# A change to a kernel

A Trainium2 kernel in Tile. Each change is traced through the code before it is run; then its result is given, and at the end why.

## The reference

~~~python
import math
import jax, jax.numpy as jnp
from jax import lax
import numpy as np
D_MODEL = 2048
BATCH = 1
SEQ = 512
DEPTH = 1
CHUNK = 64
Q_BLOCK = 128
EPS = 1e-6
SB_HEADS = 8
SB_HEAD_DIM = 128
SB_WIDTH = SB_HEADS * SB_HEAD_DIM
MLA_HEADS = 8
MLA_NOPE_DIM = 128
MLA_ROPE_DIM = 64
MLA_QK_DIM = MLA_NOPE_DIM + MLA_ROPE_DIM
MLA_V_DIM = 128
MLA_WIDTH = MLA_HEADS * MLA_V_DIM
Q_LORA_RANK = 512
KV_LORA_RANK = 256
ROPE_THETA = 10000.0
D_MIX = SB_WIDTH + MLA_WIDTH
IN_SPLITS = (SB_WIDTH, SB_WIDTH, SB_WIDTH, SB_WIDTH,
             Q_LORA_RANK, KV_LORA_RANK, MLA_ROPE_DIM, MLA_WIDTH)
D_IN = sum(IN_SPLITS)
kernel_name = 'hybrid_stickbreak_mla_block'
def rms_norm(x, w):
    xf = x.astype(jnp.float32)
    y = xf * lax.rsqrt(jnp.mean(xf * xf, axis=-1, keepdims=True) + EPS)
    return (y * w.astype(jnp.float32)).astype(x.dtype)
def rope_tables(positions):
    inv_freq = ROPE_THETA ** (-jnp.arange(0, MLA_ROPE_DIM, 2, dtype=jnp.float32) / MLA_ROPE_DIM)
    ang = positions.astype(jnp.float32)[..., None] * inv_freq
    return jnp.cos(ang), jnp.sin(ang)
def apply_rope(x, cos, sin):
    x1, x2 = jnp.split(x.astype(jnp.float32), 2, axis=-1)
    out = jnp.concatenate([x1 * cos - x2 * sin, x2 * cos + x1 * sin], axis=-1)
    return out.astype(x.dtype)
def to_heads(t, n_heads):
    b, s, _ = t.shape
    return t.reshape(b, s, n_heads, -1).transpose(0, 2, 1, 3)
def from_heads(t):
    b, h, s, d = t.shape
    return t.transpose(0, 2, 1, 3).reshape(b, s, h * d)
def stick_breaking_attention(q, k, v):
    seq, d = q.shape[2], q.shape[3]
    scale = 1.0 / math.sqrt(d)
    outs = []
    for b0 in range(0, seq, Q_BLOCK):
        kl = b0 + Q_BLOCK
        z = jnp.einsum('bhqd,bhkd->bhqk', q[:, :, b0:kl], k[:, :, :kl]).astype(jnp.float32) * scale
        t_idx = b0 + jnp.arange(Q_BLOCK)[:, None]
        s_idx = jnp.arange(kl)[None, :]
        before = s_idx < t_idx
        log_keep = jnp.where(before, jax.nn.log_sigmoid(-z), 0.0)
        later = lax.cumsum(log_keep, axis=3, reverse=True) - log_keep
        a = jnp.where(before, jnp.exp(jax.nn.log_sigmoid(z) + later), 0.0)
        outs.append(jnp.einsum('bhqk,bhkd->bhqd', a.astype(v.dtype), v[:, :, :kl]))
    return jnp.concatenate(outs, axis=2)
def chunk_causal_softmax_attention(q, k, v):
    seq, d = q.shape[2], q.shape[3]
    scale = 1.0 / math.sqrt(d)
    outs = []
    for b0 in range(0, seq, Q_BLOCK):
        kl = b0 + Q_BLOCK
        s_ = jnp.einsum('bhqd,bhkd->bhqk', q[:, :, b0:kl], k[:, :, :kl]).astype(jnp.float32) * scale
        t_chunk = (b0 + jnp.arange(Q_BLOCK))[:, None] // CHUNK
        s_chunk = jnp.arange(kl)[None, :] // CHUNK
        s_ = jnp.where(s_chunk <= t_chunk, s_, -jnp.inf)
        p = jax.nn.softmax(s_, axis=-1)
        outs.append(jnp.einsum('bhqk,bhkd->bhqd', p.astype(v.dtype), v[:, :, :kl]))
    return jnp.concatenate(outs, axis=2)
def hybrid_layer(x, cos, sin, pre_norm_w, w_in, q_norm_w, w_q_up, kv_norm_w, w_kv_up, w_out, post_norm_w):
    b, s, _ = x.shape
    h = rms_norm(x, pre_norm_w)
    proj = h @ w_in
    split_pts = tuple(int(i) for i in np.cumsum(IN_SPLITS)[:-1])
    sb_q, sb_k, sb_v, sb_gate, c_q, c_kv, k_rope, mla_gate = jnp.split(proj, split_pts, axis=-1)
    o_a = from_heads(stick_breaking_attention(to_heads(sb_q, SB_HEADS),
                                              to_heads(sb_k, SB_HEADS),
                                              to_heads(sb_v, SB_HEADS)))
    q_full = (rms_norm(c_q, q_norm_w) @ w_q_up).reshape(b, s, MLA_HEADS, MLA_QK_DIM)
    q_nope, q_rot = jnp.split(q_full, [MLA_NOPE_DIM], axis=-1)
    q_rot = apply_rope(q_rot, cos[:, :, None, :], sin[:, :, None, :])
    kv = (rms_norm(c_kv, kv_norm_w) @ w_kv_up).reshape(b, s, MLA_HEADS, MLA_NOPE_DIM + MLA_V_DIM)
    k_nope, v_mla = jnp.split(kv, [MLA_NOPE_DIM], axis=-1)
    k_rot = apply_rope(k_rope, cos, sin)
    k_rot = jnp.broadcast_to(k_rot[:, :, None, :], (b, s, MLA_HEADS, MLA_ROPE_DIM))
    q_mla = jnp.concatenate([q_nope, q_rot], axis=-1).transpose(0, 2, 1, 3)
    k_mla = jnp.concatenate([k_nope, k_rot], axis=-1).transpose(0, 2, 1, 3)
    o_b = from_heads(chunk_causal_softmax_attention(q_mla, k_mla, v_mla.transpose(0, 2, 1, 3)))
    mixed = jnp.concatenate([o_a * jax.nn.silu(sb_gate), o_b * jax.nn.silu(mla_gate)], axis=-1)
    y = mixed @ w_out
    return x + rms_norm(y, post_norm_w)
def setup_inputs(seed: int = 0) -> dict:
    key = jax.random.key(seed)
    ks = jax.random.split(key, 12)
    f32 = jnp.float32
    x = jax.random.normal(ks[0], (BATCH, SEQ, D_MODEL), f32)
    positions = jnp.broadcast_to(jnp.arange(SEQ, dtype=jnp.int32)[None, :], (BATCH, SEQ))
    pre_norm_w = 1.0 + 0.05 * jax.random.normal(ks[1], (DEPTH, D_MODEL), f32)
    w_in = jax.random.normal(ks[2], (DEPTH, D_MODEL, D_IN), f32) * D_MODEL ** -0.5
    q_norm_w = 1.0 + 0.05 * jax.random.normal(ks[3], (DEPTH, Q_LORA_RANK), f32)
    w_q_up = jax.random.normal(ks[4], (DEPTH, Q_LORA_RANK, MLA_HEADS * MLA_QK_DIM), f32) * Q_LORA_RANK ** -0.5
    kv_norm_w = 1.0 + 0.05 * jax.random.normal(ks[5], (DEPTH, KV_LORA_RANK), f32)
    w_kv_up = jax.random.normal(ks[6], (DEPTH, KV_LORA_RANK, MLA_HEADS * (MLA_NOPE_DIM + MLA_V_DIM)), f32) * KV_LORA_RANK ** -0.5
    w_out = jax.random.normal(ks[7], (DEPTH, D_MIX, D_MODEL), f32) * D_MIX ** -0.5
    post_norm_w = 1.0 + 0.05 * jax.random.normal(ks[8], (DEPTH, D_MODEL), f32)
    return {'x': x, 'positions': positions, 'pre_norm_w': pre_norm_w, 'w_in': w_in,
            'q_norm_w': q_norm_w, 'w_q_up': w_q_up, 'kv_norm_w': kv_norm_w, 'w_kv_up': w_kv_up,
            'w_out': w_out, 'post_norm_w': post_norm_w}
def reference(x, positions, pre_norm_w, w_in, q_norm_w, w_q_up, kv_norm_w, w_kv_up, w_out, post_norm_w):
    cos, sin = rope_tables(positions)
    for i in range(DEPTH):
        x = hybrid_layer(x, cos, sin, pre_norm_w[i], w_in[i], q_norm_w[i], w_q_up[i],
                         kv_norm_w[i], w_kv_up[i], w_out[i], post_norm_w[i])
    return x
_drawn_inputs = setup_inputs
def setup_inputs(seed=0):
    import zlib
    import numpy as np
    out = dict(_drawn_inputs(seed))
    spreads = {}
    factors = {'q_norm_w': 8.0, 'kv_norm_w': 5.421}
    for name, (base, spread) in spreads.items():
        noise = np.random.default_rng([zlib.crc32(name.encode()), seed]).standard_normal(out[name].shape)
        drawn = base * np.exp(spread * noise) if base else spread * noise
        out[name] = __import__('jax').numpy.asarray(drawn.astype(out[name].dtype))
    for name, factor in factors.items():
        out[name] = (out[name] * factor).astype(out[name].dtype)
    return out
~~~

## The kernel

This version passes the check below.

~~~python
import math
from contextlib import ExitStack
import numpy as np
import concourse.bass as bass
import concourse.tile as tile
from concourse import mybir
from concourse._compat import with_exitstack
F32 = mybir.dt.float32
F32R = mybir.dt.float32r
BF16 = mybir.dt.bfloat16
I32 = mybir.dt.int32
AF = mybir.ActivationFunctionType
ALU = mybir.AluOpType
AX = mybir.AxisListType
PSUM = bass.MemoryType.PSUM
P = 128
S = 512
D = 2048
NK = D // P
NB = S // P
H = 8
EPS = 1e-6
NEG = -1.0e30
SB_SCALE = 1.0 / math.sqrt(128.0)
MLA_SCALE = 1.0 / math.sqrt(192.0)
MAGIC = 12582912.0
TWO_PI = 2.0 * math.pi
SIN_MAX = 3.1415925
SLOTS = {"g": 48, "q4": 4, "row": 6, "tr": 4, "t": 4, "gt": 2, "mv": 4, "qrt": 8}
N_RAW = 4
N_WARM = 10
N_HI = 3
def _bits(v, n):
    m, e = math.frexp(v)
    return math.ldexp(float(round(math.ldexp(m, n))), e - n)
def _parts(v, widths):
    out = []
    for n in widths:
        c = _bits(v, n)
        out.append(c)
        v -= c
    out.append(v)
    return out
@with_exitstack
def block(ctx: ExitStack, tc: tile.TileContext, a: dict):
    nc = tc.nc
    act, dve, pool, pe = nc.scalar, nc.vector, nc.gpsimd, nc.tensor
    const = ctx.enter_context(tc.tile_pool(name="const", bufs=1))
    gen = ctx.enter_context(tc.tile_pool(name="gen", bufs=1))
    dram = ctx.enter_context(tc.tile_pool(name="dram", bufs=1, space=bass.MemoryType.DRAM))
    ring = ctx.enter_context(tc.tile_pool(name="ring", bufs=N_RAW))
    tiny = ctx.enter_context(tc.tile_pool(name="tiny", bufs=16))
    psum = ctx.enter_context(tc.tile_pool(name="psum", bufs=4, space=PSUM))
    def g(name, dt=F32, tag="g"):
        return gen.tile([P, S], dt, tag=tag, name=name, bufs=SLOTS[tag])
    def bank(name, dt=F32):
        return psum.tile([P, S], dt, tag="ps", name=name, bufs=4)
    def zbank(name, dt=F32):
        return psum.tile([P, S], dt, tag="z", name=name, bufs=2)
    def tbank(name, dt=F32):
        return psum.tile([P, S], dt, tag="t", name=name, bufs=2)
    def sm(name):
        return g(name, tag="row")[:, :P]
    def tn(name, n=1):
        return tiny.tile([P, n], F32, tag="tiny", name=name)
    def load(out, in_):
        tc.keep_in_program_order(nc.sync.dma_start(out=out, in_=in_))
    def tokens(t, b):
        return t[:, b * P:(b + 1) * P]
    def split(hi, lo, src, scale=None, pin=False):
        if scale is None:
            i = act.copy(out=hi, in_=src)
            j = dve.tensor_tensor(out=lo, in0=src, in1=hi.bitcast(F32), op=ALU.subtract)
            if pin:
                tc.keep_in_program_order(i)
                tc.keep_in_program_order(j)
        else:
            act.activation(out=hi, in_=src, func=AF.Copy, scale=scale)
            dve.scalar_tensor_tensor(out=lo, in0=src, scalar=scale, in1=hi.bitcast(F32), op0=ALU.mult, op1=ALU.subtract)
    def weights(src, n):
        raw = ring.tile([P, 1024], F32, tag="raw", name="raw", bufs=N_RAW)
        load(out=raw[:, :n], in_=src)
        hi = ring.tile([P, 1024], F32R, tag="whi", name="whi", bufs=N_HI)
        lo = ring.tile([P, 1024], F32R, tag="wlo", name="wlo", bufs=N_HI)
        split(hi[:, :n], lo[:, :n], raw[:, :n])
        return hi, lo
    def small_weights(src, n, pin=False):
        raw = ring.tile([P, 768], F32, tag="mraw", name="mraw", bufs=1)
        pool.dma_start(out=raw[:, :n], in_=src)
        hi = ring.tile([P, 768], F32R, tag="mhi", name="mhi", bufs=1)
        lo = ring.tile([P, 768], F32R, tag="mlo", name="mlo", bufs=1)
        split(hi[:, :n], lo[:, :n], raw[:, :n], pin=pin)
        return hi, lo
    def mm(out, lhsT, rhs, start, stop, **kw):
        tc.keep_in_program_order(pe.matmul(out=out, lhsT=lhsT, rhs=rhs, start=start, stop=stop, **kw))
    def transpose(out, in_, identity):
        tc.keep_in_program_order(pe.transpose(out, in_, identity))
    def mm3(out, sth, stl, mvh, mvl, first, last, **kw):
        mm(out, sth, mvh, first, False, **kw)
        mm(out, sth, mvl, False, False, **kw)
        mm(out, stl, mvh, False, last, **kw)
    pre_w = const.tile([P, NK], F32, name="pre_w")
    nc.scalar.dma_start(out=pre_w, in_=a["pre_w"])
    mhalf = const.tile([P, NB], F32, name="mhalf")
    pool.memset(mhalf, -0.5)
    zero = const.tile([P, 1], F32, name="zero")
    pool.memset(zero, 0.0)
    warm = tn("warm")
    act.activation(out=warm, in_=zero, func=AF.Square)
    ones = const.tile([P, P], F32, name="ones")
    pool.memset(ones, 1.0)
    ident = const.tile([P, P], F32, name="ident")
    pool.affine_select(out=ident, in_=ones, compare_op=ALU.is_equal, fill=0.0, base=0, pattern=[[-1, P]], channel_multiplier=1)
    ident_r = const.tile([P, P], F32R, name="ident_r")
    zeros = sm("zeros")
    pool.memset(zeros, 0.0)
    m_sb = const.tile([P, P], F32, name="m_sb")
    pool.affine_select(out=m_sb, in_=zeros, compare_op=ALU.is_gt, fill=NEG, base=0, pattern=[[-1, P]], channel_multiplier=1)
    rstd_bc = const.tile([P, S], F32, name="rstd_bc")
    def rms_factor(name, ss, n, cols):
        m = tn(name + "_m", cols)
        dve.tensor_scalar(out=m, in0=ss, scalar1=1.0 / n, scalar2=EPS, op0=ALU.mult, op1=ALU.add)
        r = const.tile([P, cols], F32, name=name)
        pool.tensor_tensor(out=r, in0=m, in1=mhalf[:, :cols], op=ALU.pow)
        return r
    idle = g("idle", BF16)
    dve.memset(idle, 0.0)
    wb = zbank("warm_ps")
    for _ in range(N_WARM):
        mm(wb, idle[:, :P], idle, True, True)
    hh, hl = [], []
    ssx = const.tile([P, NB, 4], F32, name="ssx")
    x_pieces = [(b, i) for b in range(NB) for i in range(4)]
    def load_h(k, cuts=(slice(0, S),)):
        xk = g(f"xt{k}")
        hi, lo = g(f"hh{k}", F32R), g(f"hl{k}", F32R)
        hh.append(hi)
        hl.append(lo)
        for c in cuts:
            load(out=xk[:, c], in_=a["xt"][k][:, c])
            split(hi[:, c], lo[:, c], xk[:, c], scale=pre_w[:, k:k + 1])
            yield
    def square_x(n):
        for b, i in x_pieces[:n]:
            xx = g(f"xs{b}_{i}")
            load(out=xx, in_=a["x"][b * P:(b + 1) * P, i * S:(i + 1) * S])
            act.activation(out=xx, in_=xx, func=AF.Square, accum_out=ssx[:, b, i:i + 1])
        del x_pieces[:n]
    def group_proj(src, width, banks, first=False):
        cuts = [(0, 1), (1, 2)] if first else [(0, 2)]
        cuts += [(k, k + 2) for k in range(2, NK, 2)]
        for k0, k1 in cuts:
            parts = []
            if first:
                parts = [load_h(k, (slice(0, 256), slice(256, S)) if k == 0 else (slice(0, S),)) for k in range(k0, k1)]
                for p_ in parts:
                    next(p_)
            i, o = k0 // 2, (k0 % 2) * width
            wh, wl = weights(src[i, :, o:o + (k1 - k0) * width], (k1 - k0) * width)
            for p_ in parts:
                next(p_, None)
            for k in range(k0, k1):
                c = slice((k - k0) * width, (k - k0 + 1) * width)
                if first and k == 0:
                    for st, mv in ((hh, wh), (hl, wh), (hh, wl)):
                        for b in range(NB):
                            mm(banks[b][:, :width], tokens(st[k], b), mv[:, c], st is hh and mv is wh, False)
                    continue
                for b in range(NB):
                    mm3(banks[b][:, :width], tokens(hh[k], b), tokens(hl[k], b), wh[:, c], wl[:, c], k == 0, k == NK - 1)
                    yield
            if first and k0 >= 4:
                square_x(3)
    def column_proj(t, out):
        for half in range(2):
            wh, wl = weights(a["w_t"][t, half], 1024)
            for j in range(8):
                k = half * 8 + j
                c = slice(j * P, (j + 1) * P)
                mm3(out, wh[:, c], wl[:, c], hh[k], hl[k], k == 0, k == NK - 1)
                yield
    cq_banks = [zbank("cq") for _ in range(2)] + [tbank("cq") for _ in range(2)]
    for _ in group_proj(a["w_cq"], 512, cq_banks, first=True):
        pass
    pos_i = tiny.tile([P, NB], I32, tag="tinyi", name="pos_i", bufs=1)
    pool.dma_start(out=pos_i, in_=a["pos"])
    pos = tn("pos", NB)
    tc.keep_in_program_order(dve.tensor_copy(out=pos, in_=pos_i))
    freq = sm("freq")[:, :32]
    pool.dma_start(out=freq, in_=a["freq"])
    ang = sm("ang")
    for b in range(NB):
        tc.keep_in_program_order(dve.tensor_scalar(out=ang[:, b * 32:(b + 1) * 32], in0=freq, scalar1=pos[:, b:b + 1], scalar2=None, op0=ALU.mult))
    def rounded(src, scale, name):
        t = sm(name)
        dve.tensor_scalar(out=t, in0=src, scalar1=scale, scalar2=MAGIC, op0=ALU.mult, op1=ALU.add)
        dve.tensor_scalar(out=t, in0=t, scalar1=-MAGIC, scalar2=None, op0=ALU.add)
        return t
    def fma(out, x, c, y):
        dve.scalar_tensor_tensor(out=out, in0=x, scalar=c, in1=y, op0=ALU.mult, op1=ALU.add)
    def turns(n, unit, name):
        c1, c2, c3 = _parts(math.fmod(unit / TWO_PI, 1.0), (12, 12))
        t = sm(name)
        dve.tensor_scalar(out=t, in0=n, scalar1=c1, scalar2=None, op0=ALU.mult)
        w = rounded(t, 1.0, name + "w")
        dve.tensor_tensor(out=t, in0=t, in1=w, op=ALU.subtract)
        fma(t, n, c2, t)
        fma(t, n, c3, t)
        return t
    def reduced(r, name):
        w = rounded(r, 1.0 / TWO_PI, name)
        for p_ in _parts(TWO_PI, (12, 12)):
            fma(r, w, -p_, r)
    big = rounded(ang, 2.0 ** -20, "big")
    fma(ang, big, -2.0 ** 20, ang)
    f1 = turns(big, 2.0 ** 20, "f1")
    mid = rounded(ang, 2.0 ** -8, "mid")
    fma(ang, mid, -2.0 ** 8, ang)
    f2 = turns(mid, 2.0 ** 8, "f2")
    dve.tensor_tensor(out=f1, in0=f1, in1=f2, op=ALU.add)
    reduced(ang, "w1")
    fma(ang, f1, TWO_PI, ang)
    reduced(ang, "w2")
    dve.tensor_scalar(out=ang, in0=ang, scalar1=SIN_MAX, scalar2=-SIN_MAX, op0=ALU.min, op1=ALU.max)
    sin = sm("sin")
    tc.keep_in_program_order(act.activation(out=sin, in_=ang, func=AF.Sin))
    neg = sm("neg")
    dve.tensor_scalar(out=neg, in0=ang, scalar1=-1.0, scalar2=None, op0=ALU.mult)
    dve.tensor_tensor(out=ang, in0=ang, in1=neg, op=ALU.max)
    dve.tensor_scalar(out=ang, in0=ang, scalar1=-1.0, scalar2=math.pi / 2, op0=ALU.mult, op1=ALU.add)
    cos = sm("cos")
    act.activation(out=cos, in_=ang, func=AF.Sin)
    tabs = {}
    for nm, s in (("k", 1.0), ("q", MLA_SCALE)):
        ct = const.tile([P, NB, 2, 32], F32, name="cos_" + nm)
        st = const.tile([P, NB, 2, 32], F32, name="sin_" + nm)
        cv, sv = cos.rearrange("p (b f) -> p b f", b=NB), sin.rearrange("p (b f) -> p b f", b=NB)
        for half in range(2):
            dve.tensor_scalar(out=ct[:, :, half, :], in0=cv, scalar1=s, scalar2=None, op0=ALU.mult)
            dve.tensor_scalar(out=st[:, :, half, :], in0=sv, scalar1=s if half else -s, scalar2=None, op0=ALU.mult)
        tabs[nm] = (ct, st)
    ss = const.tile([P, NB], F32, name="ss")
    dve.tensor_reduce(out=ss, in_=ssx, axis=AX.X, op=ALU.add)
    rstd = rms_factor("rstd", ss, D, NB)
    rq_pos = const.tile([P, NB], F32, name="rq_pos")
    dve.tensor_scalar(out=rq_pos, in0=rstd, scalar1=SB_SCALE, scalar2=None, op0=ALU.mult)
    rq_neg = const.tile([P, NB], F32, name="rq_neg")
    dve.tensor_scalar(out=rq_neg, in0=rstd, scalar1=-SB_SCALE, scalar2=None, op0=ALU.mult)
    dve.tensor_copy(out=ident_r, in_=ident)
    q_w = const.tile([P, 4], F32, name="q_w")
    pool.dma_start(out=q_w, in_=a["q_w"])
    kv_w = const.tile([P, 2], F32, name="kv_w")
    pool.dma_start(out=kv_w, in_=a["kv_w"])
    def latent(banks, n, width, name):
        ssl = const.tile([P, NB], F32, name=name + "ss")
        cs = []
        for b in range(NB):
            c = g(f"{name}{b}")
            dve.tensor_scalar(out=c[:, :width], in0=banks[b][:, :width], scalar1=rstd[:, b:b + 1], scalar2=None, op0=ALU.mult)
            junk = g("junk", tag="tr")
            act.activation(out=junk[:, :n], in_=c[:, :n], func=AF.Square, accum_out=ssl[:, b:b + 1])
            cs.append(c)
        return cs, ssl
    def latent_scale(cs, r, n):
        for b in range(NB):
            dve.tensor_scalar(out=cs[b][:, :n], in0=cs[b][:, :n], scalar1=r[:, b:b + 1], scalar2=None, op0=ALU.mult)
    def latent_t(cs, c, new_bank, w, name):
        tp = new_bank("tpc")
        for b in range(NB):
            transpose(tokens(tp, b), cs[b][:, c * P:(c + 1) * P], ident)
        hi, lo = g(f"{name}h{c}", F32R), g(f"{name}l{c}", F32R)
        split(hi, lo, tp, scale=w[:, c:c + 1])
        return hi, lo
    done = {}
    def gate(t, name):
        ps = bank("gps")
        yield from column_proj(t, ps)
        gr = g(name, tag="gt")
        dve.tensor_tensor(out=gr, in0=ps, in1=rstd_bc, op=ALU.mult)
        sg = g("sg", tag="tr")
        act.activation(out=sg, in_=gr, func=AF.Sigmoid)
        dve.tensor_tensor(out=gr, in0=gr, in1=sg, op=ALU.mult)
        return gr
    def sb_values(grp):
        banks = [bank(f"v{grp}_{b}") for b in range(NB)]
        yield from group_proj(a["w_v"][grp], S, banks)
        out = []
        for b in range(NB):
            hi, lo = g(f"vh{grp}_{b}", F32R), g(f"vl{grp}_{b}", F32R)
            split(hi, lo, banks[b], scale=rstd[:, b:b + 1])
            out.append((hi, lo))
        return out
    def sb_queries(h):
        ps = bank("qp")
        yield from column_proj(h * 3, ps)
        qh, ql = g("qh", F32R, "q4"), g("ql", F32R, "q4")
        split(qh, ql, ps)
        return qh, ql
    def sb_keys(h):
        ps = bank("kp")
        yield from column_proj(h * 3 + 1, ps)
        kr = g("kr", tag="tr")
        dve.tensor_tensor(out=kr, in0=ps, in1=rstd_bc, op=ALU.mult)
        kh, kl = g("kh", F32R, "q4"), g("kl", F32R, "q4")
        split(kh, kl, kr)
        return kh, kl
    ssy = [const.tile([P, 5], F32, name=f"ssy{b}") for b in range(NB)]
    ypw = [{} for _ in range(NB)]
    y_tags = iter(["q4"] * 4 + ["row"] * 6 + ["gt"] * 2 + ["g"] * 4)
    def square_sum(b, ps, junk):
        n = pieces[b]
        pieces[b] += 1
        act.activation(out=junk, in_=ps, func=AF.Square, scale=1.0 / math.sqrt(D), accum_out=ssy[b][:, n:n + 1])
    pieces = [0] * NB
    def out_piece(b, at, ps, pw, junk=None):
        w = ps.shape[1]
        square_sum(b, ps, (zbank("junk") if junk is None else junk)[:, :w])
        y = g(f"y{b}", tag=next(y_tags))[:, :w]
        dve.tensor_tensor(out=y, in0=ps, in1=pw, op=ALU.mult)
        ypw[b][at] = y
    def sum_piece(b, at, ps, u, pw, junk):
        w = ps.shape[1]
        y = g(f"y{b}", tag=next(y_tags))[:, :w]
        dve.tensor_tensor(out=y, in0=ps, in1=u, op=ALU.add)
        square_sum(b, y, junk[:, :w])
        dve.tensor_tensor(out=y, in0=y, in1=pw, op=ALU.mult)
        ypw[b][at] = y
    def post_weight(gi, tag="tr"):
        pw = g("pw", tag=tag)
        load(out=pw, in_=a["post_w"][0:1, gi * S:(gi + 1) * S].broadcast_to([P, S]))
        return pw
    HALF = S // 2
    w_sums = [[dram.tile([4, P, 1024], F32, name=f"w_sums{u}_{n}") for n in range(4)] for u in range(2)]
    a_sums = [(dram.tile([P, S], F32, name=f"s12_{j}"), dram.tile([P, HALF], F32, name=f"s4_{j}")) for j in range(H)]
    w_parts = {}
    def load_weight_parts(u, j):
        i, c = j // 2, slice((j % 2) * S, (j % 2 + 1) * S)
        w_parts[u, j] = []
        for gi, k in ((0, 0), (1, 0), (1, 4), (0, 4)):
            t = g("wsum", tag="qrt")
            tc.keep_in_program_order(pool.dma_start(out=t, in_=a["w_o"][2 * u + gi, k + i][:, c]))
            w_parts[u, j].append(t)
    def weight_sums(u, j):
        i, c = j // 2, slice((j % 2) * S, (j % 2 + 1) * S)
        b11, b12, b22, b21 = w_parts.pop((u, j))
        for n, (out, x, y) in ((0, (b11, b12, b11)), (2, (b12, b22, b12)), (1, (b22, b22, b11)), (3, (b21, b21, b22))):
            tc.keep_in_program_order(dve.tensor_tensor(out=out, in0=x, in1=y, op=ALU.subtract))
            tc.keep_in_program_order(pool.dma_start(out=w_sums[u][n][i][:, c], in_=out))
    def from_dram(src, w=S):
        t = g("mx", tag="mv")[:, :w]
        pool.dma_start(out=t, in_=src)
        return t
    def head_sums(h, x, y):
        t, s4 = g("st", tag="mv"), g("st4", tag="mv")[:, :HALF]
        s1, s2 = t[:, :HALF], t[:, HALF:]
        dve.tensor_tensor(out=s1, in0=x[:, HALF:], in1=y[:, HALF:], op=ALU.add)
        dve.tensor_tensor(out=s2, in0=s1, in1=x[:, :HALF], op=ALU.subtract)
        dve.tensor_tensor(out=s4, in0=y[:, :HALF], in1=s2, op=ALU.subtract)
        pool.dma_start(out=a_sums[h][0], in_=t)
        pool.dma_start(out=a_sums[h][1], in_=s4)
    k1, s12, k2, s4s = [], [], [], []
    def latent_parts(js, tag, steps=2):
        xs = []
        for j in js:
            x = from_dram(mixed[H + j])
            xs.append(x)
        for x in xs:
            fill(steps)
            tc.keep_in_program_order(dve.tensor_tensor(out=x[:, HALF:], in0=x[:, :HALF], in1=x[:, HALF:], op=ALU.subtract))
            hi, lo = g("k1h", F32R, tag), g("k1l", F32R, tag)
            split(hi, lo, x, pin=True)
            k1.append((hi, lo))
    def other_parts():
        srcs = [(a_sums[j][0], S) for j in range(H)] + [(a_sums[j][1], HALF) for j in range(H)] + [(mixed[j], S) for j in range(H)]
        ahead = [from_dram(*srcs[n]) for n in range(3)]
        for n in range(3 * H):
            x = ahead.pop(0)
            if H <= n < 2 * H:
                hl4 = g("s4", F32R)
                split(hl4[:, :HALF], hl4[:, HALF:], x, pin=True)
                s4s.append(hl4)
            else:
                hi, lo = g("kh", F32R), g("kl", F32R)
                split(hi, lo, x, pin=True)
                (s12 if n < H else k2).append((hi, lo))
            if n + 3 < 3 * H:
                ahead.append(from_dram(*srcs[n + 3]))
            if n < H or n >= 2 * H or n % 2:
                yield
    kept = []
    def keep_weights():
        def loaded(j):
            t = g("wk", tag="mv")
            load(out=t, in_=a["w_o"][2, 4 + j // 2][:, (j % 2) * S:(j % 2 + 1) * S])
            return t
        raws = [loaded(0), loaded(1)]
        for j in range(8):
            if j + 2 < 8:
                raws.append(loaded(j + 2))
            tag = ("qrt", "g")[j % 2]
            hi, lo = g("woh", F32R, tag), g("wol", F32R, tag)
            split(hi, lo, raws.pop(0), pin=True)
            kept.append((hi, lo))
            yield
    x_rows = {}
    def load_x(b0):
        for b in (b0, b0 + 1):
            x_rows[b] = []
            for i in range(4):
                xr = g("xr")
                load(out=xr, in_=a["x"][b * P:(b + 1) * P, i * S:(i + 1) * S])
                x_rows[b].append(xr)
                if i % 2:
                    yield
    def factor(which, j, r):
        lo_, hi_ = slice(r * P, (r + 1) * P), slice(HALF + r * P, HALF + (r + 1) * P)
        if which == "S4":
            return s4s[j][:, lo_], s4s[j][:, hi_]
        of, c = {"A11": (k1, lo_), "S3": (k1, hi_), "S1": (s12, lo_), "S2": (s12, hi_), "A12": (k2, lo_), "A22": (k2, hi_)}[which]
        return of[j][0][:, c], of[j][1][:, c]
    def product(banks, which, srcs, start, stop, beside=iter(())):
        for i in range(4):
            wh, wl = weights(srcs[i], 1024)
            next(beside, None)
            for j in (2 * i, 2 * i + 1):
                s_ = slice((j % 2) * S, (j % 2 + 1) * S)
                for r in range(2):
                    mm3(banks[r], *factor(which, j, r), wh[:, s_], wl[:, s_], start and j == 0, stop and j == 7,
                        skip_group_check=True)
                    yield
    def out_columns(u):
        w11, w21, w22 = ([a["w_o"][2 * u + gi, k + i] for i in range(4)] for gi, k in ((0, 0), (0, 4), (1, 4)))
        t1, t2, t3, t4 = w_sums[u]
        at = (2 * u * S, (2 * u + 1) * S)
        parts = other_parts() if u == 0 else iter(())
        x = [bank("sx") for _ in range(2)]
        yield from product(x, "A11", w11, True, False, parts)
        s1 = [g("s1", tag="t") for _ in range(2)]
        s15 = [g("s15", tag="t") for _ in range(2)]
        for r in range(2):
            act.copy(out=s1[r], in_=x[r])
        v = [bank("sv") for _ in range(2)]
        yield from product(v, "S3", t3, True, False, parts)
        z = [zbank("sz") for _ in range(2)]
        beside = parts if u == 0 else keep_weights()
        yield from product(z, "S1", t1, True, True, beside)
        for r in range(2):
            dve.tensor_tensor(out=s15[r], in0=z[r], in1=s1[r], op=ALU.add)
        y = [tbank("sy") for _ in range(2)]
        yield from product(y, "S2", t2, True, True, beside)
        for r in range(2):
            dve.tensor_tensor(out=s1[r], in0=y[r], in1=s1[r], op=ALU.add)
            dve.tensor_tensor(out=s15[r], in0=y[r], in1=s15[r], op=ALU.add)
        pws = [post_weight(2 * u), post_weight(2 * u + 1)]
        junk = g("junk", tag="tr")
        for r in range(2):
            sum_piece(2 + r, at[1], v[r], s15[r], pws[1], junk)
        z = [zbank("sz") for _ in range(2)]
        yield from product(z, "S4", w22, True, True, parts if u == 0 else load_x(2))
        for r in range(2):
            sum_piece(r, at[1], z[r], s15[r], pws[1], junk)
        yield from product(v, "A22", t4, False, True, iter(()) if u == 0 else load_x(0))
        for r in range(2):
            sum_piece(2 + r, at[0], v[r], s1[r], pws[0], junk)
        if u == 0:
            yield from product(x, "A12", w21, False, True)
            for r in range(2):
                out_piece(r, at[0], x[r], pws[0], junk)
            return
        for b in (2, 3):
            residual(b)
        for b in (0, 1):
            for j in range(8):
                mm3(x[b], *factor("A12", j, b), *kept[j], False, j == 7, skip_group_check=True)
                yield
            out_piece(b, at[0], x[b], pws[0], junk)
            residual(b, b == 1)
    def residual(b, tail=False):
        xs = x_rows[b]
        n = pieces[b]
        part = tn("part")
        dve.tensor_reduce(out=part, in_=ssy[b][:, :n - 1], axis=AX.X, op=ALU.add)
        dve.tensor_scalar(out=part, in0=part, scalar1=EPS, scalar2=None, op0=ALU.add)
        r2 = tn("r2")
        pool.tensor_tensor(out=r2, in0=ssy[b][:, n - 1:n], in1=part, op=ALU.add)
        pool.tensor_tensor(out=r2, in0=r2, in1=mhalf[:, :1], op=ALU.pow)
        for i, (at, y) in enumerate(sorted(ypw[b].items())):
            w = y.shape[1]
            o = xs[at // S][:, at % S:at % S + w]
            if tail and i == 1:
                act.activation(out=y, in_=y, func=AF.Copy, scale=r2)
                pool.tensor_tensor(out=o, in0=y, in1=o, op=ALU.add)
            else:
                dve.scalar_tensor_tensor(out=o, in0=y, scalar=r2, in1=o, op0=ALU.mult, op1=ALU.add)
            (nc.sync, nc.scalar)[i % 2].dma_start(out=a["out"][b * P:(b + 1) * P, at:at + w], in_=o)
    def filler():
        yield from group_proj(a["w_ckv"], 320, kv_banks)
        done["ckv",] = True
        for h in range(H):
            done["mgate", h] = yield from gate(24 + h, "mg")
        for h in range(H):
            if h % 4 == 0:
                done["v", h // 4] = yield from sb_values(h // 4)
            done["q", h] = yield from sb_queries(h)
            done["k", h] = yield from sb_keys(h)
            done["gate", h] = yield from gate(h * 3 + 2, "gt")
        for u in range(2):
            yield from out_columns(u)
    steps = filler()
    taken = [0]
    def fill(n):
        for _ in range(n):
            next(steps, None)
        taken[0] += n
    def need(*key):
        while key not in done:
            fill(1)
        return done[key]
    def rotary_queries(grp, new_bank):
        ct, st = tabs["q"]
        shape = [P, 4, 2, 32]
        raw = ring.tile([P, 1024], F32, tag="raw", name="raw", bufs=N_RAW)
        load(out=raw, in_=a["w_qr"][grp])
        ws = []
        for i in range(2):
            tag = ("q4", "t")[grp]
            hi, lo = g("wqh", F32R, tag), g("wql", F32R, tag)
            split(hi, lo, raw[:, i * S:(i + 1) * S])
            ws.append((hi, lo))
        ps = [new_bank("qrp") for _ in range(2)]
        for c in range(4):
            if c == 0:
                fill(5)
            wh, wl = ws[c // 2]
            s_ = slice((c % 2) * 256, (c % 2 + 1) * 256)
            for b in range(NB):
                o = ps[b // 2][:, (b % 2) * 256:(b % 2 + 1) * 256]
                mm3(o, tokens(cq[c][0], b), tokens(cq[c][1], b), wh[:, s_], wl[:, s_], c == 0 and b % 2 == 0, c == 3 and b % 2 == 1,
                    skip_group_check=True)
        stacks = []
        for b in range(NB):
            x = ps[b // 2][:, (b % 2) * 256:(b % 2 + 1) * 256].rearrange("p (h s f) -> p h s f", h=4, s=2)
            uw = g("qru", tag="tr")
            u4, w4 = (uw[:, i * 256:(i + 1) * 256].rearrange("p (h s f) -> p h s f", h=4, s=2) for i in range(2))
            dve.tensor_tensor(out=u4, in0=x, in1=ct[:, b].unsqueeze(1).broadcast_to(shape), op=ALU.mult)
            dve.tensor_tensor(out=w4, in0=x[:, :, ::-1, :], in1=st[:, b].unsqueeze(1).broadcast_to(shape), op=ALU.mult)
            dve.tensor_tensor(out=uw[:, :256], in0=uw[:, :256], in1=uw[:, 256:], op=ALU.add)
            u3 = uw[:, :256].rearrange("p (h f) -> p h f", h=4)
            q2 = g("qst", F32R, "row")
            q4 = q2.rearrange("p (h s f) -> p h s f", h=4, s=2)
            split(q4[:, :, 0, :], q4[:, :, 1, :], u3)
            stacks.append(q2)
        return stacks
    def rotary_turn(stacks):
        out = []
        for h in range(4):
            tp = zbank("qtp", F32R)
            for b in range(NB):
                transpose(tokens(tp, b), tokens(stacks[b], h), ident_r)
            t = g("qrt", F32R, "qrt")
            act.copy(out=t, in_=tp.bitcast(F32))
            out.append(t)
            fill(2)
        return out
    cqs, ssq = latent(cq_banks, 512, 512, "cq")
    latent_scale(cqs, rms_factor("rcq", ssq, 512, NB), 512)
    kv_banks = [bank("ckv") for _ in range(NB)]
    fill(20)
    cq = []
    for c in range(4):
        cq.append(latent_t(cqs, c, tbank, q_w, "cqt"))
        fill(2)
    stacks = [rotary_queries(0, zbank), rotary_queries(1, tbank)]
    fill(2)
    qrs = rotary_turn(stacks[0])
    fill(4)
    qrs += rotary_turn(stacks[1])
    rb_ps = zbank("rb_ps")
    for b in range(NB):
        dg = sm("dg")
        dve.tensor_scalar(out=dg, in0=ident, scalar1=rstd[:, b:b + 1], scalar2=None, op0=ALU.mult)
        mm(tokens(rb_ps, b), ones, dg, True, True)
    act.copy(out=rstd_bc, in_=rb_ps)
    while ("ckv",) not in done:
        fill(1)
    ckvs, sskv = latent(kv_banks, 256, 320, "ckv")
    ct, st = tabs["k"]
    kst = []
    for b in range(NB):
        x = ckvs[b][:, 256:320].rearrange("p (s f) -> p s f", s=2)
        uw = g("kru", tag="tr")
        u, w = (uw[:, i * 64:(i + 1) * 64].rearrange("p (s f) -> p s f", s=2) for i in range(2))
        dve.tensor_tensor(out=u, in0=x, in1=ct[:, b], op=ALU.mult)
        dve.tensor_tensor(out=w, in0=x[:, ::-1, :], in1=st[:, b], op=ALU.mult)
        dve.tensor_tensor(out=u, in0=u, in1=w, op=ALU.add)
        ks = g("krs", F32R, "row")
        for i in range(2):
            split(ks[:, i * 64:(i + 1) * 64], ks[:, P + i * 64:P + (i + 1) * 64], uw[:, :64])
        kst.append(ks)
    latent_scale(ckvs, rms_factor("rckv", sskv, 256, NB), 256)
    def row_tiles(name):
        t0, t1, t2 = (g(name, tag="row") for _ in range(3))
        return [t0[:, 384:], t1[:, :256], t0[:, :384], t2]
    class Weighted:
        def __init__(self, rows, vals, c0):
            self.rows, self.vals, self.c0, self.av, self.t = rows, vals, c0, None, {}
        def turn(self, j):
            tp = tbank("tp")
            for b in range(j, NB):
                transpose(tokens(tp, b), self.rows[b][:, j * P:(j + 1) * P], ident)
            th, tl = g("th", F32R, "t"), g("tl", F32R, "t")
            if j == NB - 1:
                pool.memset(tokens(th, 2).bitcast(F32), 0.0)
                pool.memset(tokens(tl, 2).bitcast(F32), 0.0)
            split(th[:, j * P:], tl[:, j * P:], tp[:, j * P:])
            self.t[j] = th, tl
        def add(self, j):
            if j == 0:
                self.av = tbank("av")
            lo_col = min(j, 2) * P
            (th, tl), (vh, vl) = self.t.pop(j), self.vals[j]
            c = slice(self.c0, self.c0 + P)
            mm3(self.av[:, lo_col:], vh[:, c], vl[:, c], th[:, lo_col:], tl[:, lo_col:], j == 0, j == NB - 1)
        def finish(self, gt):
            out = g("mix", tag="tr")
            dve.tensor_tensor(out=out, in0=self.av, in1=gt, op=ALU.mult)
            return out
    def put_aside(i, t):
        pool.dma_start(out=mixed[i], in_=t)
    def mla_values(pair):
        wh, wl = small_weights(a["w_kvv"][pair], 512)
        out = []
        for b in range(NB):
            ps = zbank("mv")
            for c in range(2):
                s_ = slice(c * 256, (c + 1) * 256)
                mm3(ps[:, :256], tokens(ckv[c][0], b), tokens(ckv[c][1], b), wh[:, s_], wl[:, s_], c == 0, c == 1)
            v = g("mv", F32R, "mv")
            split(v[:, :256], v[:, 256:], ps[:, :256])
            out.append((v[:, :256], v[:, 256:]))
            fill(1)
        return out
    class Latent:
        def __init__(self, h):
            self.w = small_weights(a["w_head"][h], 768, pin=h == 0)
            self.qr = qrs[h]
        def queries(self):
            wh, wl = self.w
            ps = zbank("mqp")
            for c in range(4):
                s_ = slice(c * P, (c + 1) * P)
                mm3(ps, wh[:, s_], wl[:, s_], cq[c][0], cq[c][1], c == 0, c == 3)
            self.q = g("mqh", F32R, "q4"), g("mql", F32R, "q4")
            split(*self.q, ps, scale=MLA_SCALE)
        def keys(self):
            wh, wl = self.w
            ps = zbank("mkp")
            for c in range(2):
                s_ = slice(512 + c * P, 512 + (c + 1) * P)
                mm3(ps, wh[:, s_], wl[:, s_], ckv[c][0], ckv[c][1], c == 0, c == 1)
            self.k = g("mkh", F32R, "q4"), g("mkl", F32R, "q4")
            split(*self.k, ps)
            self.rows = row_tiles("p")
        def scores(self, b):
            (qh, ql), (kh, kl) = self.q, self.k
            n = (b + 1) * P
            w = max(n, 256)
            z = zbank("mz")
            mm3(z[:, :w], tokens(qh, b), tokens(ql, b), kh[:, :w], kl[:, :w], True, False)
            mm(z[:, :w], tokens(self.qr, b), krh[:, :w], False, False)
            mm(z[:, :w], tokens(self.qr, b), krl[:, :w], False, True)
            dve.memset(z[:64, n - 64:n], NEG)
            nm, sm_, ri = tn("nm"), tn("sm"), tn("ri")
            dve.tensor_reduce(out=nm, in_=z[:, :n], axis=AX.X, op=ALU.max, negate=True)
            p_ = self.rows[b]
            act.activation(out=p_, in_=z[:, :n], func=AF.Exp, bias=nm, accum_out=sm_)
            dve.reciprocal(out=ri, in_=sm_)
            dve.tensor_scalar(out=p_, in0=p_, scalar1=ri, scalar2=None, op0=ALU.mult)
    mixed = [dram.tile([P, S], F32, name=f"mixed{i}") for i in range(2 * H)]
    heads = {0: Latent(0)}
    fill(8)
    ktp = [zbank("ktp", F32R) for _ in range(2)]
    krt = []
    for i in range(2):
        for b in range(NB):
            transpose(tokens(ktp[i], b), tokens(kst[b], i), ident_r)
        t = g("krt", F32R)
        act.copy(out=t, in_=ktp[i].bitcast(F32))
        krt.append(t)
    krh, krl = krt
    ckv = []
    for c in range(2):
        fill(1)
        ckv.append(latent_t(ckvs, c, tbank, kv_w, "ckvt"))
    vals = {}
    for h in range(H + 1):
        cur = nxt = None
        if h < H:
            nxt = heads[h] if h in heads else heads.setdefault(h, Latent(h))
            nxt.queries()
        if h:
            cur = Weighted(heads[h - 1].rows, vals[(h - 1) // 2], ((h - 1) % 2) * P)
            cur.turn(0)
        if nxt:
            nxt.keys()
        else:
            fill(2)
        fill(2)
        if cur:
            cur.add(0)
            cur.turn(1)
        fill(2)
        if h == 0:
            fill(2)
        if nxt:
            nxt.scores(0)
            nxt.scores(1)
        else:
            fill(1)
        if cur:
            cur.add(1)
            cur.turn(2)
        fill(3)
        if nxt:
            nxt.scores(2)
        if cur:
            cur.add(2)
            cur.turn(3)
        fill(2)
        if nxt:
            nxt.scores(3)
        fill(1)
        if cur:
            cur.add(3)
            put_aside(H + h - 1, cur.finish(need("mgate", h - 1)))
        if h < H and h % 2 == 0:
            fill(2)
            vals[h // 2] = mla_values(h // 2)
            fill(2)
        fill(max(0, 4 * NK + NK * (h + 2) - taken[0]))
    def load_parts(j):
        for u in range(2):
            load_weight_parts(u, j)
    w_todo = {0: [0, 1], 1: [2], 2: [3], 3: [4], 4: [5, 6], 5: [7]}
    load_parts(0)
    for h in range(H):
        late = None
        for n, j in enumerate(w_todo.get(h, ())):
            if n:
                weight_sums(1, late)
                load_parts(j)
                fill(30)
            else:
                fill(10)
            weight_sums(0, j)
            late = j
        if h == H - 1:
            latent_parts(range(4, 8), "g")
        kh, kl = need("k", h)
        qh, ql = need("q", h)
        fill(4)
        rows = row_tiles("beta")
        x = from_dram(mixed[H + h])
        for b in range(NB):
            n = (b + 1) * P
            w = max(n, 256)
            z = zbank("z")
            mm3(z[:, :w], tokens(qh, b), tokens(ql, b), kh[:, :w], kl[:, :w], True, True)
            dve.tensor_tensor(out=z[:, n - P:n], in0=z[:, n - P:n], in1=m_sb, op=ALU.add)
            keep, prod, beta = g("keep", tag="tr"), g("prod", tag="tr"), rows[b]
            act.activation(out=keep[:, :n], in_=z[:, :n], func=AF.Sigmoid, scale=rq_neg[:, b:b + 1])
            act.activation(out=beta, in_=z[:, :n], func=AF.Sigmoid, scale=rq_pos[:, b:b + 1])
            dve.tensor_tensor_scan(out=prod[:, :n][:, ::-1], data0=keep[:, :n][:, ::-1], data1=zero.broadcast_to([P, n]),
                                   initial=1.0, op0=ALU.mult, op1=ALU.add)
            dve.tensor_tensor(out=beta[:, :n - 1], in0=beta[:, :n - 1], in1=prod[:, 1:n], op=ALU.mult)
            fill((1, 3, 3, 7)[b])
        if late is not None:
            weight_sums(1, late)
        if h == H - 2:
            latent_parts(range(4), "qrt", 0)
        cur = Weighted(rows, need("v", h // 4), (h % 4) * P)
        for j in range(NB):
            cur.turn(j)
            fill(3)
            cur.add(j)
        for j in w_todo.get(h + 1, ())[:1]:
            load_parts(j)
        out = cur.finish(need("gate", h))
        put_aside(h, out)
        head_sums(h, x, out)
    for _ in steps:
        pass
def _layout(x, positions, pre_norm_w, w_in, q_norm_w, w_q_up, kv_norm_w, w_kv_up, w_out, post_norm_w):
    def c(v):
        return np.ascontiguousarray(v)
    x, pos = np.asarray(x)[0], np.asarray(positions)[0]
    w = np.asarray(w_in)[0].reshape(NK, P, -1)
    wq, wkv = np.asarray(w_q_up)[0].reshape(4, P, H, 192), np.asarray(w_kv_up)[0].reshape(2, P, H, 256)
    cols = []
    for h in range(H):
        cols += [h * P, 1024 + h * P, 3072 + h * P]
    cols += [4928 + h * P for h in range(H)]
    w_t = np.stack([w[:, :, o:o + P].reshape(2, 8, P, P).transpose(0, 2, 1, 3).reshape(2, P, 1024) for o in cols])
    def grouped(o, n):
        return w[:, :, o:o + n].reshape(8, 2, P, n).transpose(0, 2, 1, 3).reshape(8, P, 2 * n)
    w_head = np.concatenate([
        wq[..., :128].transpose(2, 1, 0, 3).reshape(H, P, 512),
        wkv[..., :128].transpose(2, 1, 0, 3).reshape(H, P, 256),
    ], axis=2)
    return {
        "xt": c(x.T.reshape(NK, P, S)),
        "x": c(x),
        "pos": c(pos.reshape(NB, P).T),
        "pre_w": c(np.asarray(pre_norm_w)[0].reshape(NK, P).T),
        "q_w": c(np.asarray(q_norm_w)[0].reshape(4, P).T),
        "kv_w": c(np.asarray(kv_norm_w)[0].reshape(2, P).T),
        "post_w": c(np.asarray(post_norm_w)),
        "w_t": c(w_t),
        "w_v": c(np.stack([grouped(2048, 512), grouped(2560, 512)])),
        "w_cq": c(grouped(4096, 512)),
        "w_ckv": c(grouped(4608, 320)),
        "w_qr": c(wq[..., 128:].reshape(4, P, 2, 256).transpose(2, 1, 0, 3).reshape(2, P, 1024)),
        "w_head": c(w_head),
        "w_kvv": c(wkv[..., 128:].reshape(2, P, 4, 256).transpose(2, 1, 0, 3).reshape(4, P, 512)),
        "w_o": c(np.roll(np.asarray(w_out)[0], 1024, axis=0).reshape(8, 2, P, 4, 512).transpose(3, 0, 2, 1, 4).reshape(4, 8, P, 1024)),
        "freq": c(np.broadcast_to(np.float32(10000.0) ** (-np.arange(0, 64, 2, dtype=np.float32) / np.float32(64)), (P, 32))),
    }
def kernel(**inputs):
    import concourse.bacc as bacc
    from concourse.bass_utils import run_bass_kernel_spmd
    arrays = _layout(**inputs)
    nc = bacc.Bacc("TRN2", target_bir_lowering=False, num_devices=1, dynamic_dma_scratch_size=4096)
    aps = {n: nc.dram_tensor("in_" + n, v.shape, mybir.dt.from_np(v.dtype), kind="ExternalInput").ap() for n, v in arrays.items()}
    aps["out"] = nc.dram_tensor("out_0", (S, D), F32, kind="ExternalOutput").ap()
    with tile.TileContext(nc) as tc:
        block(tc, aps)
    r = run_bass_kernel_spmd(nc, [{"in_" + n: v for n, v in arrays.items()}], core_ids=[0])
    return r.results[0]["out_0"].reshape(1, S, D)
~~~

## The check

Each version is built for the chip and then run in the instruction-level simulator with its race detector on. The run must end, and the outputs must be finite and agree with the reference within bounds. A version can fail by a data race, a semaphore race, a deadlock, NaN or inf, wrong values, a read of memory that it has not written, or a refusal by the build. The simulator fills memory that was never written with NaN and refuses most reads of bytes that still belong to an earlier tile. Tile gives a tile its slot at its first write; tiles of one tag take their slots in the order in which the code first writes them, while other ready work may be reordered; a deadlock over slots is found when the kernel is built. The race detector takes semaphore waits and drains, with what follows from them, as order. Queue order serves between TensorE's matmuls and transposes, except in the row-tile case below; on another engine it does not order a compute instruction's write after an earlier compute instruction's read, whatever the distance. It also counts as data races, when nothing orders them, two engines on one PSUM bank and 32-partition quadrant, reads included; two matmuls from different row tiles of one tiling mode into one bank and quadrant; and two Pool instructions in which different Q7 cores both read or both write the same 16 partitions, the cores being counted from each operand's start partition. A wait on an engine's compute instruction covers its earlier compute instructions. Most reads of SBUF or PSUM bytes last written under another tensor's name are refused, padding included.

## Change 1, to the kernel above

~~~diff
--- before.py
+++ after.py
@@ -758,7 +758,7 @@
             latent_parts(range(4, 8), "g")
         kh, kl = need("k", h)
         qh, ql = need("q", h)
-        fill(4)
+        fill(6 if h < H - 1 else 4)
         rows = row_tiles("beta")
         x = from_dram(mixed[H + h])
         for b in range(NB):
~~~

### Trace

1. The diff has one hunk, in the stick-breaking head loop. `fill(4)` becomes `fill(6)` for h = 0..6 and stays 4 for h = 7. No buffer, tag, shape or index is edited. Two more `filler()` steps are traced before `rows = row_tiles("beta")`, so the emission order against tags `q4`, `gt`, `tr`, `mv`, `ps`, `raw`, `whi` and `wlo` may shift.

2. Step numbers come first. `group_proj(w_ckv)` has 64 yields, and eight `mgate` calls at 16 each bring this to 192. The last MLA line, `fill(max(0, 4 * NK + NK * (h + 2) - taken[0]))`, ends at 224 for h = 8. Its fills run 96, 112, 130, 144, 162, 176, 194, 208, 224. `v0` ends at 256, so q0, k0 and gate0 are done at steps 273, 289 and 305. Then q1 is done at 321, k1 at 337, gate1 at 353, v1 at 513, k4 at 545, q7 at 673, k7 at 689 and gate7 at 705.

3. Does the shift accumulate over heads?
   - h = 0: 224+10+30 = 264, and `need("k", 0)` raises it to 289. The old path then gave 293, 307, 319; the new one gives 295, 309, 321.
   - h = 1: 331, then `need` raises it to 337, as before.
   - h = 4: 465+10+30 = 505, raised to 545.
   - h = 6: 625, raised to 641, ending at 673.
   - h = 7: 681 after `latent_parts`, raised to 689, then the old path.

   Every head re-aligns at `need("k", h)`, so the lead never exceeds two steps.

4. Count from k done as step 0. Events that are not plain matmuls fall at 8 (weights), 16 (gate finish, next weights), 24 (weights) and 32 (q of h+1 finishes, k weights start). Old score-loop fills cover 5, 6-8, 9-11, 12-18; new ones 7, 8-10, 11-13, 14-20. Event 8 stays in b = 1 and event 16 in b = 3. Turn fills were 19-21, 22-24, 25-27, 28-30 and become 21-23, 24-26, 27-29, 30-32. Event 24 stays in j = 1. Event 32 moves from the next head into j = 3, between `cur.turn(3)` and `cur.add(3)`.

5. Could `qh`/`ql` of h+1 take `q4` slots still needed? `SLOTS["q4"]` is 4: q and k of head h fill it. The new pair reuses two of these four slots. Their last readers are the b = 3 `mm3(z[:, :w], tokens(qh, b), ...)`, traced before any `cur.turn`. The release therefore has no later instruction behind it. Closed.

6. Event 32 also starts `bank("kp")`, and its matmuls precede `add(3)` in the pinned PE order. The `ps` sequence is qp, kp, gps, qp, kp with four slots, so the new kp takes qp of head h, whose `split(qh, ql, ps)` came before the scores. At h = 3, event 32 is instead the third weights pair of `v1`; its four banks were first written at steps 449-452, the same place as before.

7. Can the new weights stall PE ahead of `add(3)` in a cycle? `N_HI` is 3, so the pair at 32 reuses the pair from 8, last read at step 15, earlier on PE. `raw` has 4 slots, freed by earlier splits. `load` is pinned on sync, where only weight loads precede it in this phase. None of these waits on `add(3)`, and the `th`, `tl` pair was split beforehand. Closed.

8. The `tr` and `gt` orders: `gr` and `sg` still come after `keep` and `prod` of b = 3 (event 16), and `kr` stays in `need`, since k completes there. The `mix` tile remains after the gate. First-write order in both tags is unchanged.

9. Two other weight loads move. At h = 4 step 505 now ends `fill(30)`, before `weight_sums(0, 6)`. At h = 7 step 681 falls in the last `fill(steps)` of `latent_parts(range(4, 8), "g")`, before the pinned split for j = 7. The filler's weight splits are unpinned (`pin=False`) and use `whi`/`wlo`, disjoint from `qrt`, `g` and `mv`, and they wait on nothing from those pinned instructions.

10. Does the out phase start early? `out_columns(0)` starts at 705, inside h = 7's b = 3 fill (700-707), unchanged because of the `h < H - 1` guard. So `y_tags`, `s12` and the `mixed` reads keep their places.

11. Data and synchronisation: each accumulation group keeps its matmul order and start flags. Semaphores come from the framework. Values are unchanged.

12. Forecast: no fault is met. The riskiest new access is the early write of `qh`/`ql` before `add(3)`, closed by the b = 3 score `mm3` being the slots' last reader and traced earlier. A pass is expected; what remains is scheduler behaviour that is not printed.

Verdict before the run: it passes the check (chance of passing: 93 in 100).

### Result

The version passed the check. It also gave the right result on a Trainium2 chip.

## Why change 1 passed

A near version produced NaN or inf:

~~~text
NonfiniteError: s12_7_614 has 65536 nan elements, 100%
~~~

From that version to this one:

~~~diff
--- before.py
+++ after.py
@@ -759,5 +759,5 @@
         kh, kl = need("k", h)
         qh, ql = need("q", h)
-        fill(6)
+        fill(6 if h < H - 1 else 4)
         rows = row_tiles("beta")
         x = from_dram(mixed[H + h])
~~~

The break point is the last head's hand-over to the output phase. At h = 7, `need("k", h)` ends at step 689 whatever earlier heads took. With `fill(4)`, the score fills (1+3+3+7) and the four `fill(3)` calls end at 693+14+12 = 719. Only then is `head_sums(h, x, out)` traced, which writes `a_sums[7]`.

`out_columns(0)` starts at step 705. `product` calls `next(beside, None)` every four steps: 705, 709, 713, 717, 721. The fifth call runs `other_parts` at n = 4, and `ahead.append(from_dram(*srcs[n + 3]))` reads `a_sums[7][0]`, named `s12_7`. That is two steps after 719.

With the near version's `fill(6)`, the last `fill(3)` of h = 7 ends at 721 (695+14+12), so this read is traced before its only writer. The dependency that results is write after read, and the read finds unwritten DRAM. The message fits exactly: `s12_7_614 has 65536 nan`, 128 x 512, the whole tile.

`fill(6 if h < H - 1 else 4)` keeps 719 for the last head. Heads 0 to 6 gain at most two steps, and the next `need("k", h)` absorbs them. The deciding rule comes from the code's trace order; the check supplies the NaN fill.

The trace in hindsight. The forecast was right. Steps 3 and 10 decided it: re-alignment at 689, and the guard that leaves h = 7 unchanged, with `s12` named among the reads that keep their place. Step 10 is false in one count: "b = 3 fill (700-707)" is 701-707. Step 6 is false where it says that the four banks of `v1` are first written in "the same place as before". With k3 done at 433, the old b = 3 fill covered 445-451, so step 452 fell in the first `fill(3)`, after `cur.turn(0)`; the new b = 3 fill covers 447-453, so the fourth bank's first write moves ahead of `cur.turn(0)`. The order of first writes in tag `ps` is unchanged, so the slip does no harm. The step counts in 2 to 4 and 9 recount correctly. The trace never computed the margin, 719 against the `s12_7` read at 721, and ranked the `q4` reuse as riskiest instead. The pass settles the doubt about scheduler behaviour for this build. How the near version behaves on a chip was not run.

To carry over. When a change moves fill counts in a software-pipelined generator, count the step at which the generator first reads each DRAM scratch tile, and compare it with the last step traced before that tile's writer, above all for the last head.
